# Attention score and transpose PSUM buffers re-laid in one 4096-column tensor, with two transpose slots

A Trainium2 kernel in raw Bass, reviewed for correctness before it was run.

## The reference

~~~python
import jax, jax.numpy as jnp
from jax import lax
import numpy as np
D_MODEL = 1024
BATCH = 1
SEQ = 512
DEPTH = 2
CTX_LEN = 256
GRID_W = 64
HEAD_DIM = 64
A_HEADS = 6
A_KV_HEADS = 2
B_HEADS = 6
B_KV_HEADS = 2
C_GROUPS = 4
C_GROUP_DIM = 64
A_Q = A_HEADS * HEAD_DIM
A_KV = A_KV_HEADS * HEAD_DIM
B_Q = B_HEADS * HEAD_DIM
B_KV = B_KV_HEADS * HEAD_DIM
C_WIDTH = C_GROUPS * C_GROUP_DIM
MIX_WIDTH = A_Q + B_Q + C_WIDTH
D_IN = A_Q + 2 * A_KV + B_Q + 2 * B_KV + C_WIDTH
WINDOW = 128
BLOCK = 128
D_FF = 2816
ROPE_THETA = 10000.0
NORM_EPS = 1e-6
N_MOD = 9
NEG_INF = -1e30
kernel_name = "hybrid_window_axial_fourier_macaron_dit"
def rms_norm(x, g):
    xf = x.astype(jnp.float32)
    y = xf * lax.rsqrt(jnp.mean(xf * xf, axis=-1, keepdims=True) + NORM_EPS)
    return (y * g.astype(jnp.float32)).astype(x.dtype)
def modulate(x, shift, scale):
    return x * (1 + scale) + shift
def swiglu(x, w_gate, w_up, w_down):
    return (jax.nn.silu(x @ w_gate) * (x @ w_up)) @ w_down
def axial_rope_angles(length):
    t = jnp.arange(length)
    row = (t // GRID_W).astype(jnp.float32)
    col = (t % GRID_W).astype(jnp.float32)
    half = HEAD_DIM // 2
    inv = ROPE_THETA ** (-jnp.arange(0, half, 2, dtype=jnp.float32) / half)
    return row[:, None] * inv, col[:, None] * inv
def _rotate_half(x, ang):
    n2 = x.shape[-1] // 2
    cos = jnp.cos(ang)[:, None, :]
    sin = jnp.sin(ang)[:, None, :]
    x1, x2 = x[..., :n2], x[..., n2:]
    return jnp.concatenate([x1 * cos - x2 * sin, x2 * cos + x1 * sin], axis=-1)
def apply_axial_rope(x, ang_row, ang_col):
    xf = x.astype(jnp.float32)
    half = HEAD_DIM // 2
    out = jnp.concatenate([_rotate_half(xf[..., :half], ang_row),
                           _rotate_half(xf[..., half:], ang_col)], axis=-1)
    return out.astype(x.dtype)
def split_mixer_inputs(u):
    bn, length = u.shape[:2]
    sizes = (A_Q, A_KV, A_KV, B_Q, B_KV, B_KV, C_WIDTH)
    idx = [int(i) for i in np.cumsum(sizes)[:-1]]
    qa, ka, va, qb, kb, vb, uf = jnp.split(u, idx, axis=-1)
    heads = lambda t: t.reshape(bn, length, -1, HEAD_DIM)
    return heads(qa), heads(ka), heads(va), heads(qb), heads(kb), heads(vb), uf
def window_attention_latent(q, k, v, k_ctx, v_ctx, sink):
    bn, length = q.shape[:2]
    nb = length // BLOCK
    g = A_HEADS // A_KV_HEADS
    span = BLOCK + 2 * WINDOW
    scale = HEAD_DIM ** -0.5
    qb = q.reshape(bn, nb, BLOCK, A_KV_HEADS, g, HEAD_DIM)
    pad = ((0, 0), (WINDOW, WINDOW), (0, 0), (0, 0))
    kp, vp = jnp.pad(k, pad), jnp.pad(v, pad)
    def band(t):
        return jnp.concatenate(
            [t[:, s:s + length].reshape(bn, nb, BLOCK, A_KV_HEADS, HEAD_DIM) for s in (0, BLOCK, 2 * BLOCK)],
            axis=2)
    kb, vb = band(kp), band(vp)
    s_band = jnp.einsum('bnqkgd,bnskd->bnkgqs', qb, kb, preferred_element_type=jnp.float32) * scale
    s_ctx = jnp.einsum('bnqkgd,bskd->bnkgqs', qb, k_ctx, preferred_element_type=jnp.float32) * scale
    qpos = jnp.arange(nb)[:, None, None] * BLOCK + jnp.arange(BLOCK)[None, :, None]
    kpos = jnp.arange(nb)[:, None, None] * BLOCK - WINDOW + jnp.arange(span)[None, None, :]
    valid = (jnp.abs(kpos - qpos) <= WINDOW) & (kpos >= 0) & (kpos < length)
    s_band = jnp.where(valid[None, :, None, None], s_band, NEG_INF)
    sink_l = jnp.broadcast_to(sink.astype(jnp.float32).reshape(1, 1, A_KV_HEADS, g, 1, 1),
                              s_band.shape[:-1] + (1,))
    p = jax.nn.softmax(jnp.concatenate([s_band, s_ctx, sink_l], axis=-1), axis=-1)
    lc = k_ctx.shape[1]
    p_band = p[..., :span].astype(v.dtype)
    p_ctx = p[..., span:span + lc].astype(v.dtype)
    o = (jnp.einsum('bnkgqs,bnskd->bnqkgd', p_band, vb)
         + jnp.einsum('bnkgqs,bskd->bnqkgd', p_ctx, v_ctx))
    return o.reshape(bn, length, A_Q)
def global_attention_latent(q, k, v, k_ctx, v_ctx):
    bn, length = q.shape[:2]
    nb = length // BLOCK
    g = B_HEADS // B_KV_HEADS
    scale = HEAD_DIM ** -0.5
    qb = q.reshape(bn, nb, BLOCK, B_KV_HEADS, g, HEAD_DIM).transpose(1, 0, 2, 3, 4, 5)
    def one_block(qblk):
        s_lat = jnp.einsum('bqkgd,bskd->bkgqs', qblk, k, preferred_element_type=jnp.float32) * scale
        s_ctx = jnp.einsum('bqkgd,bskd->bkgqs', qblk, k_ctx, preferred_element_type=jnp.float32) * scale
        p = jax.nn.softmax(jnp.concatenate([s_lat, s_ctx], axis=-1), axis=-1).astype(v.dtype)
        return (jnp.einsum('bkgqs,bskd->bqkgd', p[..., :length], v)
                + jnp.einsum('bkgqs,bskd->bqkgd', p[..., length:], v_ctx))
    o = lax.map(one_block, qb)
    return o.transpose(1, 0, 2, 3, 4, 5).reshape(bn, length, B_Q)
def ctx_attention(q, k, v, sink=None):
    bn, lc, hq, _ = q.shape
    hk = k.shape[2]
    g = hq // hk
    qg = q.reshape(bn, lc, hk, g, HEAD_DIM)
    s = jnp.einsum('bqkgd,bskd->bkgqs', qg, k, preferred_element_type=jnp.float32) * (HEAD_DIM ** -0.5)
    if sink is not None:
        sink_l = jnp.broadcast_to(sink.astype(jnp.float32).reshape(1, hk, g, 1, 1), s.shape[:-1] + (1,))
        s = jnp.concatenate([s, sink_l], axis=-1)
    p = jax.nn.softmax(s, axis=-1)[..., :lc].astype(v.dtype)
    o = jnp.einsum('bkgqs,bskd->bqkgd', p, v)
    return o.reshape(bn, lc, hq * HEAD_DIM)
def fourier_mix(u, w_four):
    bn, length = u.shape[:2]
    ug = u.astype(jnp.float32).reshape(bn, length, C_GROUPS, C_GROUP_DIM)
    f = jnp.fft.fft2(ug, axes=(1, 3), norm='ortho').real.astype(u.dtype)
    return jnp.einsum('blgc,gcd->blgd', f, w_four).reshape(bn, length, C_WIDTH)
def trunk_layer(h, hc, c, c_ctx, p, ang_row, ang_col, update_ctx):
    mod = (jax.nn.silu(c) @ p['w_ada'] + p['b_ada'])[:, None, :]
    mod_c = jax.nn.silu(c_ctx) @ p['w_ada'] + p['b_ada']
    s1, sc1, g1, s2, sc2, g2, s3, sc3, g3 = jnp.split(mod, N_MOD, axis=-1)
    s1c, sc1c, g1c, s2c, sc2c, g2c, s3c, sc3c, g3c = jnp.split(mod_c, N_MOD, axis=-1)
    h = h + 0.5 * g1 * swiglu(modulate(rms_norm(h, p['g_ffn1']), s1, sc1), p['w1_gate'], p['w1_up'], p['w1_down'])
    hc = hc + 0.5 * g1c * swiglu(modulate(rms_norm(hc, p['g_ffn1']), s1c, sc1c), p['w1_gate'], p['w1_up'], p['w1_down'])
    qa, ka, va, qb, kb, vb, uf = split_mixer_inputs(modulate(rms_norm(h, p['g_mix']), s2, sc2) @ p['w_in'])
    qa_c, ka_c, va_c, qb_c, kb_c, vb_c, uf_c = split_mixer_inputs(
        modulate(rms_norm(hc, p['g_mix']), s2c, sc2c) @ p['w_in'])
    qb, kb = rms_norm(qb, p['g_qn']), rms_norm(kb, p['g_kn'])
    qb_c, kb_c = rms_norm(qb_c, p['g_qn']), rms_norm(kb_c, p['g_kn'])
    qa, ka = apply_axial_rope(qa, ang_row, ang_col), apply_axial_rope(ka, ang_row, ang_col)
    qb, kb = apply_axial_rope(qb, ang_row, ang_col), apply_axial_rope(kb, ang_row, ang_col)
    o = jnp.concatenate([
        window_attention_latent(qa, ka, va, ka_c, va_c, p['sink']),
        global_attention_latent(qb, kb, vb, kb_c, vb_c),
        fourier_mix(uf, p['w_four']),
    ], axis=-1) @ p['w_out']
    h = h + g2 * o
    h = h + 0.5 * g3 * swiglu(modulate(rms_norm(h, p['g_ffn2']), s3, sc3), p['w2_gate'], p['w2_up'], p['w2_down'])
    if update_ctx:
        oc = jnp.concatenate([
            ctx_attention(qa_c, ka_c, va_c, p['sink']),
            ctx_attention(qb_c, kb_c, vb_c),
            fourier_mix(uf_c, p['w_four']),
        ], axis=-1) @ p['w_out']
        hc = hc + g2c * oc
        hc = hc + 0.5 * g3c * swiglu(modulate(rms_norm(hc, p['g_ffn2']), s3c, sc3c),
                                     p['w2_gate'], p['w2_up'], p['w2_down'])
    return h, hc
def setup_inputs(seed: int = 0) -> dict:
    key = jax.random.key(seed)
    ks = jax.random.split(key, 24)
    f32 = jnp.float32
    nrm = lambda k, shape, s: jax.random.normal(k, shape, f32) * s
    gain = lambda k, shape: 1.0 + 0.02 * jax.random.normal(k, shape, f32)
    D, L = DEPTH, D_MODEL
    return {
        'x': nrm(ks[0], (BATCH, SEQ, D_MODEL), 1.0),
        'c': nrm(ks[1], (BATCH, D_MODEL), 1.0),
        'ctx': nrm(ks[2], (BATCH, CTX_LEN, D_MODEL), 1.0),
        'c_ctx': nrm(ks[3], (D_MODEL,), 1.0),
        'w_ada': nrm(ks[4], (D, L, N_MOD * L), 0.5 * L ** -0.5),
        'b_ada': nrm(ks[5], (D, N_MOD * L), 0.01),
        'g_ffn1': gain(ks[6], (D, L)),
        'g_mix': gain(ks[7], (D, L)),
        'g_ffn2': gain(ks[8], (D, L)),
        'w_in': nrm(ks[9], (D, L, D_IN), L ** -0.5),
        'g_qn': gain(ks[10], (D, HEAD_DIM)),
        'g_kn': gain(ks[11], (D, HEAD_DIM)),
        'sink': nrm(ks[12], (D, A_HEADS), 0.5),
        'w_four': nrm(ks[13], (D, C_GROUPS, C_GROUP_DIM, C_GROUP_DIM), C_GROUP_DIM ** -0.5),
        'w_out': nrm(ks[14], (D, MIX_WIDTH, L), MIX_WIDTH ** -0.5),
        'w1_gate': nrm(ks[15], (D, L, D_FF), L ** -0.5),
        'w1_up': nrm(ks[16], (D, L, D_FF), L ** -0.5),
        'w1_down': nrm(ks[17], (D, D_FF, L), D_FF ** -0.5),
        'w2_gate': nrm(ks[18], (D, L, D_FF), L ** -0.5),
        'w2_up': nrm(ks[19], (D, L, D_FF), L ** -0.5),
        'w2_down': nrm(ks[20], (D, D_FF, L), D_FF ** -0.5),
        'g_final': gain(ks[21], (L,)),
    }
def reference(x, c, ctx, c_ctx, w_ada, b_ada, g_ffn1, g_mix, g_ffn2, w_in, g_qn, g_kn, sink, w_four,
              w_out, w1_gate, w1_up, w1_down, w2_gate, w2_up, w2_down, g_final):
    length = x.shape[1]
    ang_row, ang_col = axial_rope_angles(length)
    h, hc = x, ctx
    for l in range(DEPTH):
        p = {
            'w_ada': w_ada[l], 'b_ada': b_ada[l], 'g_ffn1': g_ffn1[l], 'g_mix': g_mix[l], 'g_ffn2': g_ffn2[l],
            'w_in': w_in[l], 'g_qn': g_qn[l], 'g_kn': g_kn[l], 'sink': sink[l], 'w_four': w_four[l],
            'w_out': w_out[l], 'w1_gate': w1_gate[l], 'w1_up': w1_up[l], 'w1_down': w1_down[l],
            'w2_gate': w2_gate[l], 'w2_up': w2_up[l], 'w2_down': w2_down[l],
        }
        h, hc = trunk_layer(h, hc, c, c_ctx, p, ang_row, ang_col, update_ctx=(l < DEPTH - 1))
    return rms_norm(h, g_final)
_drawn_inputs = setup_inputs
def setup_inputs(seed=0):
    import zlib
    import numpy as np
    out = dict(_drawn_inputs(seed))
    spreads = {}
    factors = {'ctx': 2.857,
     'b_ada': 5.073,
     'g_ffn1': 8.0,
     'g_mix': 8.0,
     'g_ffn2': 8.0,
     'g_qn': 8.0,
     'g_kn': 8.0,
     'sink': 8.0,
     'g_final': 2.748}
    for name, (base, spread) in spreads.items():
        noise = np.random.default_rng([zlib.crc32(name.encode()), seed]).standard_normal(out[name].shape)
        drawn = base * np.exp(spread * noise) if base else spread * noise
        out[name] = __import__('jax').numpy.asarray(drawn.astype(out[name].dtype))
    for name, factor in factors.items():
        out[name] = (out[name] * factor).astype(out[name].dtype)
    return out
~~~

## The kernel before

This version passed the check below.

Parts that the change does not touch are left out, as marked.

~~~python
from contextlib import ExitStack
import numpy as np
import concourse.bass as bass
from concourse import mybir
F32 = mybir.dt.float32
F32R = mybir.dt.float32r
BF16 = mybir.dt.bfloat16
ALU = mybir.AluOpType
ACT = mybir.ActivationFunctionType
AX = mybir.AxisListType
P = 128
D_MODEL, SEQ, CTX, DEPTH, D_FF = 1024, 512, 256, 2, 2816
GRID_W, HD, N_MOD = 64, 64, 9
NORM_EPS, NEG_INF, ROPE_THETA = 1e-6, -1e30, 10000.0
TOK = SEQ + CTX
KD = D_MODEL // P
NF = D_FF // P
GROUPS = 2
GF = NF // GROUPS
W_IN_TILES, W_OUT_TILES = 12, 8
FFN_TILES = 2 * NF + GROUPS * KD
SCALE = float(HD) ** -0.5
ADA_COLS = 384
ADA_UNITS = N_MOD * D_MODEL // ADA_COLS
UNITS_PER_STAGE = ADA_UNITS // 3
FIRST_UNITS = 6
UC = ADA_COLS // P
MODC = N_MOD * KD
KB, QB, KA, QA, VA, VB, UF = 0, (1, 2, 3), 4, (5, 6, 7), 8, 9, (10, 11)
ROPED = 8
P_RING, LAG = 3, 2
# ... lines 32 to 77 left out
def score_tiles(layer):
    blocks = 6 if layer < DEPTH - 1 else 4
    return [(b, kv, q, g) for b in range(2) for kv in range(2) for q in range(blocks) for g in range(3)]
def key_blocks(branch, q):
    if q >= 4:
        return []
    return list(range(max(0, q - 1), min(3, q + 1) + 1)) if branch == 0 else [0, 1, 2, 3]
def build(nc, x_t, ctx_t, c_cols, w_ada, b_ada, gains, g_final, qk_gain, sink, w_in, w_four, w_out,
# ... lines 86 to 89 left out
    with ctx:
        sem_of = {}
        def sem(name):
            sem_of[name] = ctx.enter_context(nc.semaphore(name))
# ... lines 94 to 125 left out
        vec_gate = sb("vec_gate", [P, 2, KD])
        row_max = sb("row_max", [P, 2])
        neg_max = sb("neg_max", [P, 4])
        row_sum = sb("row_sum", [P, 4])
# ... lines 130 to 152 left out
        qkl = sb("qkl", [P, 2, TOK], F32R, work + 18432)
        roped = sb("roped", [P, 2, TOK], F32, work + 24576)
        rot = sb("rot", [P, 2, SEQ], F32, work + 30720)
        ucos = sb("ucos", [P, 2, SEQ], F32, work + 34816)
        rope_tab = sb("rope_tab", [P, 2, SEQ], F32, work + 38912)
        un = sb("un", [P, 2, TOK], F32, work + 43008)
        uf = sb("uf", [P, 2, TOK], F32, work + 49152)
        pos_lat = sb("pos_lat", [P, 2, 4, SEQ], F32, work + 55296)
        pos_ctx = sb("pos_ctx", [P, 2, 2, CTX], F32, work + 71680)
        v1 = sb("v1", [P, 6, 2, 2 * P], F32, work + 75776)
        four = sb("four", [P, 2, 2 * P], F32, work + 88064)
        wf = sb("wf", [P, 2, P], F32, work + 90112)
        k2 = sb("k2", [P, 2, 2, TOK], F32R, work + 12288)
        q2 = sb("q2", [P, 2, 3, TOK], F32R, work + 24576)
        prob = sb("prob", [P, P_RING, TOK], F32, work + 43008)
        diag = sb("diag", [P, 2, 3, P], F32, work + 52224)
        pth = sb("pth", [P, 2, 6, 3 * P], F32R, work + 55296)
        ptl = sb("ptl", [P, 2, 6, 3 * P], F32R, work + 73728)
        corr = acc[:].rearrange("p (s n) -> p s n", s=2)
        osum = rstd[:].rearrange("p (s n) -> p s n", s=2)
        scratch = nc.dram_tensor("qk_parts", [8, 2, P, TOK], F32).ap()
        ring = [ctx.enter_context(nc.psum_tensor(f"ring{i}", [P, 1024], F32)) for i in range(2)]
        side = ctx.enter_context(nc.psum_tensor("side", [P, 1024], F32))
        bank = [ctx.enter_context(nc.psum_tensor(f"bank{i}", [P, 512], F32)) for i in range(2)]
        const_loaded, more_loaded = sem("const_loaded"), sem("more_loaded")
        h_loaded = sem("h_loaded")
        w_loaded = [sem("w_loaded_even"), sem("w_loaded_odd")]
        whi_ready, wlo_ready, mm_done = sem("whi_ready"), sem("wlo_ready"), sem("mm_done")
        consts_ready = sem("consts_ready")
        cond_ready, sink_ready = sem("cond_ready"), sem("sink_ready")
        ada_first_loaded = [sem(f"ada_first_loaded{i}") for i in range(4)]
        ada_loaded = sem("ada_loaded")
        ada_lat_done, ada_prod_done, ada_ctx_done = sem("ada_lat_done"), sem("ada_prod_done"), sem("ada_ctx_done")
        ada_turned, ada_red_done = sem("ada_turned"), sem("ada_red_done")
        ada_row_mm, ada_row_read, first_turned = sem("ada_row_mm"), sem("ada_row_read"), sem("first_turned")
        gate_ready = sem("gate_ready")
        silu_done, prod_done, ahi_done, alo_done = sem("silu_done"), sem("prod_done"), sem("ahi_done"), sem("alo_done")
        resid_done, sq_done, acc_done, ssq_ready = sem("resid_done"), sem("sq_done"), sem("acc_done"), sem("ssq_ready")
        std_done, inv_done, vec_ready = sem("std_done"), sem("inv_done"), sem("vec_ready")
        rdiag_lat, rdiag_ctx = sem("rdiag_lat"), sem("rdiag_ctx")
        rstd_lat, rstd_ctx = sem("rstd_lat"), sem("rstd_ctx")
        t1_ready, mod_done, x_ready = sem("t1_ready"), sem("mod_done"), sem("x_ready")
        pos_loaded = sem("pos_loaded")
        tab_loaded, wf_zeroed, wf_loaded = sem("tab_loaded"), sem("wf_zeroed"), sem("wf_loaded")
        evac_done, four_mm, four_ready = sem("evac_done"), sem("four_mm"), sem("four_ready")
# ... lines 198 to 203 left out
        stack_loaded = [sem("stack_loaded_even"), sem("stack_loaded_odd")]
        sc_done, max_done, nm_ready, exp_done = sem("sc_done"), sem("max_done"), sem("nm_ready"), sem("exp_done")
        tot_done, inv_ready, diag_done = sem("tot_done"), sem("inv_ready"), sem("diag_done")
        sink_exp_done = sem("sink_exp_done")
        p_turned, pth_done, pt_ready, pv_done = sem("p_turned"), sem("pth_done"), sem("pt_ready"), sem("pv_done")
        oadd_done = sem("oadd_done")
        corr_done, osum_done, ohi_done, olo_done = sem("corr_done"), sem("osum_done"), sem("ohi_done"), sem("olo_done")
        fhi_done, flo_done = sem("fhi_done"), sem("flo_done")
        out_ready, out_stored = sem("out_ready"), sem("out_stored")
        CONSTS = 11
        def slot_free(eng, r, i=None, first=0):
            if r < 2:
                return
            name, value = plan.release[r - 2]
            if i is None:
# ... lines 219 to 223 left out
        def tile_sizes(s):
            return ([KD] * (W_IN_TILES + W_OUT_TILES) if s["kind"] == "mix"
                    else ([KD] * 2 * GF + [GF] * KD) * GROUPS)
        NK = [nk for s in stages for nk in tile_sizes(s)]
        N_TILES = len(NK)
# ... lines 229 to 338 left out
        def _(pool):
            pool.memset(ones[:], 1.0).then_inc(consts_ready, 1)
            pool.memset(head_ones[:], 0.0).then_inc(consts_ready, 1)
            pool.memset(ident[:], 0.0).then_inc(consts_ready, 1)
            pool.memset(ident_b[:], 0.0).then_inc(consts_ready, 1)
            pool.memset(band_mask[:], 0.0).then_inc(consts_ready, 1)
# ... lines 345 to 378 left out
            for s in stages:
                layer, n, ow = s["layer"], s["n"], s["out_width"]
                if s["kind"] == "mix":
# ... lines 382 to 394 left out
                    def rest_out(k):
# ... lines 396 to 398 left out
                        pool.wait_ge(ohi_done, tr + 1)
                        pool.wait_ge(diag_done, s["scores"] + min(3 * k + 9, len(s["tiles"])))
                        if k >= 1:
                            pool.wait_ge(olo_done, tr)
                        pool.tensor_tensor(xl[here, 3 * b:3 * b + 3, cols], osum[here, k % 2].rearrange("p (g q) -> p g q", q=P),
                                           xh[here, 3 * b:3 * b + 3, cols].bitcast(F32), ALU.subtract).then_inc(olo_done, 1)
                    for i, (b, kv, q, g) in enumerate(s["tiles"]):
# ... lines 406 to 408 left out
                        if g == 0 and i >= 9:
                            rest_out(i // 3 - 3)
                            pool.wait_ge(olo_done, si // 3 - 2)
                        if g == 0 and i >= 6:
                            pool.wait_ge(pv_done, si // 3 - 1)
                        pool.wait_ge(inv_ready, si + 1)
                        pool.tensor_scalar(diag[:, i // 3 % 2, g], ident[:], row_inv[:, i % 8:i % 8 + 1], None,
                                           ALU.mult).then_inc(diag_done, 1)
# ... lines 417 to 429 left out
        def act_w_in(act, s, split_hi):
# ... lines 431 to 433 left out
            def round_qk(q):
                width = w_in_width(layer, q)
                act.wait_ge(rope_done, 2 * (q0 + q) + 2)
                if q0 + q >= 2:
                    act.wait_ge(stored[q % 2], 32 * ((q0 + q) // 2))
                act.activation(qkh[:, q % 2, 0:width], roped[:, q % 2, 0:width], ACT.Copy).then_inc(qhi_done, 1)
            def head_std(j):
                width = w_in_width(layer, j)
                act.wait_ge(bn_done, 4 * layer + j - KB + 1)
                if 4 * layer + j - KB >= 1:
                    act.wait_ge(unorm_done, 4 * layer + j - KB)
                act.activation(rstd[:, 0:width], side[:, 0:width], ACT.Sqrt, bias=eps[:], scale=1.0 / HD).then_inc(bstd_done, 1)
            def round_values(b):
                for half, (a, n_) in enumerate(((0, 4), (4, 2))):
# ... lines 448 to 452 left out
            for j in range(W_IN_TILES):
# ... lines 454 to 457 left out
                if j == 2:
                    act.wait_ge(four_mm, layer + 1)
                    act.activation(four[:].rearrange("p c n -> p (c n)"), bank[0][:, 0:4 * P], ACT.Copy).then_inc(four_ready, 1)
                if j == UF[1]:
                    round_values(0)
                act.wait_ge(mm_done, tt + 1)
                if j in UF:
                    act.activation(uf[:, j % 2, 0:width], ring[j % 2][:, 0:width], ACT.Copy).then_inc(evac_done, 1)
                else:
                    if j >= 2:
# ... lines 468 to 471 left out
                    else:
                        if j > KB:
                            head_std(j - 1)
                        act.activation(acc[:, 0:width], ring[j % 2][:, 0:width], ACT.Square).then_inc(evac_done, 1)
                    if j == QB[2] + 1:
                        head_std(QB[2])
# ... lines 478 to 481 left out
        def act_fourier(act, layer):
            for blk in (0, 2, 4):
                act.wait_ge(f1_done, 6 * layer + blk + 1)
                act.activation(v1[:, blk].rearrange("p c n -> p (c n)"), bank[0][:, 0:4 * P], ACT.Copy).then_inc(v1_even, 1)
            for c in range(2):
                wd = w_in_width(layer, UF[0])
                act.wait_ge(f2_done, 2 * layer + c + 1)
                act.activation(xh[:, 6 + c, 0:wd], side[:, 0:wd], ACT.Copy).then_inc(fhi_done, 1)
        @block.scalar
        def _(act):
            def split_hi(t, slot, nk):
# ... lines 493 to 496 left out
                if not isinstance(t, int) or t >= 2:
                    act.wait_ge(mm_done, t - 1)
                act.activation(whi[:, slot, 0:nk * P], raw[:, slot, 0:nk * P], ACT.Copy).then_inc(whi_ready, 1)
            def ada_products(u, ks):
                if ks[0] == 0:
                    act.wait_ge(ada_loaded, (u + 1) * 16)
                for k in ks:
                    if not isinstance(u, int) or u * KD + k >= 2:
                        act.wait_ge(ada_ctx_done, u * KD + (k - 1))
                    act.activation(ada_tmp[:, k % 2], ada_buf[:, k], ACT.Copy, scale=scond[:, 1, k:k + 1]).then_inc(ada_prod_done, 1)
            def square(n, d, width):
                if d >= 2:
                    act.wait_ge(acc_done, (KD - 1) * n + d - 1)
                act.activation(sq[:, d % 2, 0:width], h[:, d, 0:width], ACT.Square).then_inc(sq_done, 1)
            def norm(n, width, layer, stage):
# ... lines 512 to 514 left out
                blocks = width // P
                act.activation(rms[:, 0:blocks], side[:, 0:blocks], ACT.Sqrt, bias=eps[:], scale=1.0 / D_MODEL).then_inc(std_done, 1)
                if width == TOK:
                    act.wait_ge(inv_done, n + 1)
# ... lines 519 to 521 left out
                if layer is None:
                    return
                if stage != 1:
                    act.preload_act_table(ACT.Silu)
                act.wait_ge(vec_ready, 2 * (n + 1))
                for d in range(KD):
                    act.wait_ge(t1_ready, KD * n + d + 1)
                    for c, (a, b) in enumerate(spans(width)):
                        col = MODC * layer + 3 * KD * stage + d
                        last = act.activation(xh[:, d, a:b], t1[:, d % 4, a:b], ACT.Identity, bias=modv[:, c, col:col + 1])
# ... lines 532 to 536 left out
            for u in range(FIRST_UNITS):
                act.wait_ge(ada_row_mm, u + 1)
                if u >= 2:
                    act.wait_ge(first_turned, u - 1)
                act.activation(ada_rows[:, u % 2], bank[u % 2][0:2, 0:ADA_COLS], ACT.Copy).then_inc(ada_row_read, 1)
                if u == 0:
                    act.wait_ge(h_loaded, 32)
# ... lines 544 to 547 left out
            act.wait_ge(more_loaded, 16 * 5)
            act.activation(sinks8[:], sinks[:], ACT.Copy, scale=1.0 / SCALE).then_inc(sink_ready, 1)
            split_hi(0, 0, NK[0])
            norm(0, TOK, 0, 0)
            for s in stages:
                layer, n, width, ow = s["layer"], s["n"], s["width"], s["out_width"]
                t = s["t"]
                if s["kind"] == "mix":
                    act_w_in(act, s, split_hi)
                    tiles = s["tiles"]
                    for i in range(len(tiles) + LAG + 6):
                        if i == 2:
                            act_fourier(act, layer)
                        j = i - LAG
                        if 0 <= j < len(tiles):
                            b, kv, q, g = tiles[j]
                            sj, tr = s["scores"] + j, (s["scores"] + j) // 3
                            nb = len(key_blocks(b, q)) + 2
                            act.wait_ge(p_turned, sj + 1)
                            if g == 0 and j // 3 >= 2:
                                act.wait_ge(pv_done, tr - 1)
                            act.activation(pth[:, j // 3 % 2, 0:nb, g * P:(g + 1) * P],
                                           side[:, 0:nb * P].rearrange("p (n q) -> p n q", q=P), ACT.Copy).then_inc(pth_done, 1)
                        k = i - LAG - 5
                        if k >= 0 and k % 3 == 0 and k // 3 < len(tiles) // 3:
                            b, kv, q, g = tiles[k]
                            tr = s["scores"] // 3 + k // 3
                            here, there = slice(kv * HD, kv * HD + HD), slice((1 - kv) * HD, (1 - kv) * HD + HD)
                            act.wait_ge(pv_done, tr + 1)
                            act.activation(corr[here, k // 3 % 2], bank[0][there, 0:3 * P], ACT.Copy).then_inc(corr_done, 1)
                        if i < len(tiles):
                            b, kv, q, g = tiles[i]
                            si = s["scores"] + i
                            lo = SEQ - P * len(key_blocks(b, q))
                            act.wait_ge(nm_ready, si + 1)
                            if i == 2:
                                act.wait_ge(f1_done, 6 * (layer + 1))
                            if i >= P_RING:
                                act.wait_ge(p_turned, si - P_RING + 1)
                            act.activation(prob[:, i % P_RING, lo:TOK], ring[(s["r"] + W_IN_TILES + i) % 2][:, lo:TOK], ACT.Exp,
                                           bias=neg_max[:, i % 4:i % 4 + 1], scale=SCALE,
                                           accum_out=row_sum[:, i % 4:i % 4 + 1]).then_inc(exp_done, 1)
                            if b == 0:
                                sc = 6 * layer + 3 * kv + g
                                act.activation(sink_exp[:, i % 4:i % 4 + 1], sinks[:, sc:sc + 1], ACT.Exp,
                                               bias=neg_max[:, i % 4:i % 4 + 1], scale=1.0).then_inc(sink_exp_done, 1)
                        k = i - LAG - 6
                        if k >= 0 and k % 3 == 0 and k // 3 < len(tiles) // 3:
                            b, kv, q, g = tiles[k]
                            tr = s["scores"] // 3 + k // 3
                            here = slice(kv * HD, kv * HD + HD)
                            act.wait_ge(osum_done, tr + 1)
                            act.activation(xh[here, 3 * b:3 * b + 3, q * P:(q + 1) * P],
                                           osum[here, k // 3 % 2].rearrange("p (g q) -> p g q", q=P), ACT.Copy).then_inc(ohi_done, 1)
                    act.preload_act_table(ACT.Sqrt)
                    for d in range(W_OUT_TILES):
                        tt = t + W_IN_TILES + d + 1
                        split_hi(tt, tt % 2, NK[tt])
                        act.wait_ge(resid_done, s["resid"] + d + 1)
                        square(n + 1, d, ow)
                    norm(n + 1, stages[n + 1]["width"], layer, 2)
                    continue
                for g in range(GROUPS):
                    p0 = s["pairs"] + g * GF
                    def pair(tt, f, pi, nk_next, split=True, u=None):
# ... lines 613 to 617 left out
                        if not isinstance(pi, int) or pi > 0:
                            act.wait_ge(prod_done, pi)
                        act.activation(sil[:, 0:width], ring[0][:, 0:width], ACT.Silu).then_inc(silu_done, 1)
                        split_hi(tt + 2, 0, nk_next)
                        if u is not None:
                            ada_products(u, range(KD // 2, KD))
                        act.wait_ge(prod_done, pi + 1)
                        act.activation(ah[:, f, 0:width], atmp[:, 0:width], ACT.Copy).then_inc(ahi_done, 1)
                    u0, nu = plan.ada.get((n, g), (0, 0))
                    act.preload_act_table(ACT.Silu)
# ... lines 628 to 657 left out
        def dve_w_in(dve, s, split_lo):
# ... lines 659 to 681 left out
            def rest_values(b):
                for half, (a, n_) in enumerate(((0, 4), (4, 2))):
                    dve.wait_ge(vhi_done, 4 * layer + 2 * b + half + 1)
                    for kv, hi, lo in ((0, 0, HD), (1, 3 * HD, 2 * HD)):
                        last = dve.tensor_tensor(
                            v2[:, b, a:a + n_, lo:lo + HD],
                            bank[half][:, 0:n_ * P].rearrange("p (n f) -> p n f", f=P)[:, :, kv * HD:kv * HD + HD],
                            v2[:, b, a:a + n_, hi:hi + HD].bitcast(F32), ALU.subtract)
                    last.then_inc(v_ready, 1)
            for j in range(W_IN_TILES):
                if j > 0:
                    split_lo(t + j + 1, (t + j + 1) % 2, NK[t + j + 1])
# ... lines 694 to 696 left out
                    head_norm_rope(j - 1)
                if 0 <= j - 2 < ROPED:
                    rest_qk(j - 2)
            rest_values(1)
        def dve_fourier(dve, layer):
            for blk in (1, 3, 5):
                dve.wait_ge(f1_done, 6 * layer + blk + 1)
                dve.tensor_copy(v1[:, blk].rearrange("p c n -> p (c n)"), bank[1][:, 0:4 * P]).then_inc(v1_odd, 1)
            for c in range(2):
                wd = w_in_width(layer, UF[0])
                dve.wait_ge(fhi_done, 2 * layer + c + 1)
                dve.tensor_tensor(xl[:, 6 + c, 0:wd], side[:, 0:wd], xh[:, 6 + c, 0:wd].bitcast(F32), ALU.subtract).then_inc(flo_done, 1)
        def dve_attention(dve, s):
            layer, tiles = s["layer"], s["tiles"]
            sinks_before = len(tiles) // 2 and sum(len(score_tiles(l)) // 2 for l in range(layer))
            for i in range(len(tiles) + LAG + 6):
                if i == 2:
                    dve_fourier(dve, layer)
                if i < len(tiles):
                    b, kv, q, g = tiles[i]
                    si = s["scores"] + i
                    lo = SEQ - P * len(key_blocks(b, q))
                    dve.wait_ge(sc_done, si + 1)
                    dve.reduce_max(row_max[:, i % 2:i % 2 + 1], ring[(s["r"] + W_IN_TILES + i) % 2][:, lo:TOK], AX.X).then_inc(max_done, 1)
                    dve.wait_ge(max_done, si + 1)
                    m, nm = row_max[:, i % 2:i % 2 + 1], neg_max[:, i % 4:i % 4 + 1]
                    if b == 0:
                        if i == 0:
                            dve.wait_ge(sink_ready, 1)
                        sc = 6 * layer + 3 * kv + g
                        dve.tensor_scalar(nm, m, sinks8[:, sc:sc + 1], -SCALE, ALU.max, ALU.mult).then_inc(nm_ready, 1)
                    else:
                        dve.tensor_scalar(nm, m, -SCALE, None, ALU.mult).then_inc(nm_ready, 1)
                j = i - 1
                if 0 <= j < len(tiles):
                    b, kv, q, g = tiles[j]
                    sj = s["scores"] + j
                    tot = row_sum[:, j % 4:j % 4 + 1]
                    dve.wait_ge(exp_done, sj + 1)
                    if b == 0:
                        dve.wait_ge(sink_exp_done, sinks_before + j + 1)
                        dve.tensor_tensor(row_tot[:, j % 2:j % 2 + 1], tot, sink_exp[:, j % 4:j % 4 + 1], ALU.add).then_inc(tot_done, 1)
                        dve.wait_ge(tot_done, sinks_before + j + 1)
                        tot = row_tot[:, j % 2:j % 2 + 1]
                    if j >= 8:
                        dve.wait_ge(diag_done, sj - 7)
                    dve.reciprocal(row_inv[:, j % 8:j % 8 + 1], tot).then_inc(inv_ready, 1)
                j = i - LAG
                if 0 <= j < len(tiles):
                    b, kv, q, g = tiles[j]
                    sj = s["scores"] + j
                    nb = len(key_blocks(b, q)) + 2
                    dve.wait_ge(pth_done, sj + 1)
                    part = slice(g * P, (g + 1) * P)
                    dve.tensor_tensor(ptl[:, j // 3 % 2, 0:nb, part], side[:, 0:nb * P].rearrange("p (n q) -> p n q", q=P),
                                      pth[:, j // 3 % 2, 0:nb, part].bitcast(F32), ALU.subtract).then_inc(pt_ready, 1)
                k = i - LAG - 5
                if k >= 0 and k % 3 == 0 and k // 3 < len(tiles) // 3:
                    b, kv, q, g = tiles[k]
                    tr = s["scores"] // 3 + k // 3
                    here = slice(kv * HD, kv * HD + HD)
                    dve.wait_ge(corr_done, tr + 1)
                    if k >= 6:
                        dve.wait_ge(olo_done, tr - 1)
                    o = osum[here, k // 3 % 2]
                    dve.tensor_tensor(o, bank[0][here, 0:3 * P], corr[here, k // 3 % 2], ALU.add).then_inc(oadd_done, 1)
                    dve.wait_ge(oadd_done, tr + 1)
                    dve.tensor_tensor(o, o, bank[1][here, 0:3 * P], ALU.mult).then_inc(osum_done, 1)
        @block.vector
        def _(dve):
            def split_lo(t, slot, nk):
                dve.wait_ge(whi_ready, t + 1)
                dve.tensor_tensor(wlo[:, slot, 0:nk * P], raw[:, slot, 0:nk * P], whi[:, slot, 0:nk * P].bitcast(F32),
                                  ALU.subtract).then_inc(wlo_ready, 1)
            def ada_lat(u, ks):
                for k in ks:
# ... lines 773 to 781 left out
            def ada_reduce(u):
                dve.wait_ge(ada_turned, u + 1)
                for c in range(2):
                    dve.tensor_reduce(ada_sum[:, c], bank[c][:, 0:ADA_COLS].rearrange("p (n k) -> p n k", k=P), AX.X,
                                      ALU.add).then_inc(ada_red_done, 1)
                dve.wait_ge(ada_red_done, u * 4 + 4)
# ... lines 788 to 799 left out
            def norm(n, width, layer, stage, units):
# ... lines 801 to 817 left out
                if layer is None:
                    for d in range(KD):
                        dve.scalar_tensor_tensor(out=h[:, d, 0:SEQ], in0=h[:, d, 0:SEQ], scalar=gain_final[:, d:d + 1],
                                                 in1=side[:, 0:SEQ], op0=ALU.mult, op1=ALU.mult).then_inc(out_ready, 1)
                    return
                for d in range(KD + 1):
# ... lines 824 to 854 left out
            for s in stages:
# ... lines 856 to 866 left out
                for g in range(GROUPS):
                    p0 = s["pairs"] + g * GF
                    def pair(tt, f, pi, nk_next, split=True, u=None):
# ... lines 870 to 877 left out
                        dve.wait_ge(mm_done, tt + 2)
                        dve.tensor_tensor(atmp[:, 0:width], sil[:, 0:width], ring[1][:, 0:width], ALU.mult).then_inc(prod_done, 1)
                        dve.wait_ge(ahi_done, pi + 1)
                        dve.tensor_tensor(al[:, f, 0:width], atmp[:, 0:width], ah[:, f, 0:width].bitcast(F32),
# ... lines 882 to 909 left out
        def pe_mixer(pe, s, product, product_pair):
# ... lines 911 to 932 left out
            def fourier():
                for blk in range(6):
                    if blk < 2:
                        pe.wait_ge(v_ready, 4 * layer + 3 + blk)
                    elif blk % 2 == 0:
                        pe.wait_ge(v1_even, 3 * layer + blk // 2)
                    else:
                        pe.wait_ge(v1_odd, 3 * layer + blk // 2)
                    src = blk if blk < blocks else 0
                    for c in range(2):
                        last = pe.matmul(bank[blk % 2][:, c * 2 * P:(c + 1) * 2 * P], uf[:, c, src * P:(src + 1) * P], four[:, c],
                                         start=True, stop=True)
                    last.then_inc(f1_done, 1)
# ... lines 946 to 948 left out
                for c in range(2):
                    if c == 1:
                        pe.wait_ge(flo_done, 2 * layer + 1)
                    for tab, b0, nb, (lo, hi) in ((pos_lat, 0, 4, (0, SEQ)), (pos_ctx, 4, 2, (SEQ, TOK)))[:2 if blocks == 6 else 1]:
                        for m in range(nb):
                            for part in range(2):
                                last = pe.matmul(side[:, lo:hi], v1[:, b0 + m, c, part * P:(part + 1) * P], tab[:, part, m],
                                                 start=(m == 0 and part == 0), stop=(m == nb - 1 and part == 1))
                    last.then_inc(f2_done, 1)
            for j in range(W_IN_TILES):
                slot_free(pe, r + j)
                if j == 0:
                    slot_free(pe, r + 1)
                    product_pair(n, t, TOK)
                elif j > 1:
                    pe.wait_ge(wlo_ready, t + j + 1)
                    product(ring[j % 2], j % 2, KD, xh, xl, w_in_width(layer, j))
                if j == 1:
                    pe.wait_ge(wf_loaded, 64 * (layer + 1))
                    pe.wait_ge(more_loaded, 16 * 5)
                    for c in range(2):
                        for part in range(2):
                            o = (2 * c + part) * P
                            last = pe.matmul(bank[0][:, o:o + P], chan[:, part], wf[:, c], start=True, stop=True)
                    last.then_inc(four_mm, 1)
                if 0 <= j - 1 <= QB[2]:
                    head_squares(j - 1)
                if j == UF[0]:
                    turn_values(0)
            turn_values(1)
            t += W_IN_TILES
            r += W_IN_TILES
            def scores(i):
                b, kv, q, g = tiles[i]
                keys = key_blocks(b, q)
                lo = SEQ - P * len(keys)
                z = i // (len(tiles) // 4)
                out = ring[(r + i) % 2]
                slot_free(pe, r + i)
                if i % (len(tiles) // 4) == 0:
                    pe.wait_ge(stack_loaded[z % 2], 64 * (2 * layer + z // 2 + 1))
                query = q2[:, z % 2, g, q * P:(q + 1) * P]
                if keys:
                    k0 = keys[0] * P
                    edges = []
                    if b == 0:
                        if keys[0] == q - 1:
                            edges.append((0, lo))
                        if keys[-1] == q + 1:
                            edges.append((1, SEQ - P))
                    for part in range(2):
                        pe.matmul(out[:, lo:SEQ], query, k2[:, z % 2, part, k0:k0 + SEQ - lo], start=(part == 0),
                                  stop=(part == 1 and not edges))
                    for m, (e, col) in enumerate(edges):
                        pe.matmul(out[:, col:col + P], ident_b[:], band_mask[:, e], start=False, stop=(m == len(edges) - 1))
                for part in range(2):
                    last = pe.matmul(out[:, SEQ:TOK], query, k2[:, z % 2, part, SEQ:TOK], start=(part == 0), stop=(part == 1))
                last.then_inc(sc_done, 1)
            def turn_probs(i):
                b, kv, q, g = tiles[i]
                si = s["scores"] + i
                nb = len(key_blocks(b, q)) + 2
                lo = TOK - nb * P
                pe.wait_ge(exp_done, si + 1)
                if i >= 1:
                    pe.wait_ge(pt_ready, si)
                else:
                    pe.wait_ge(flo_done, 2 * layer + 2)
                for m in range(nb):
                    last = pe.transpose(side[:, m * P:(m + 1) * P], prob[:, i % P_RING, lo + m * P:lo + (m + 1) * P], ident[:])
                last.then_inc(p_turned, 1)
            def weigh_values(k, part):
                b, kv, q, g = tiles[3 * k]
                tr = s["scores"] // 3 + k
                keys = key_blocks(b, q) + [4, 5]
                if part == 0:
                    pe.wait_ge(pt_ready, s["scores"] + 3 * k + 3)
                    pe.wait_ge(v_ready, 4 * (layer + 1))
                    pe.wait_ge(diag_done, s["scores"] + 3 * k + 3)
                    if k >= 1:
                        pe.wait_ge(osum_done, tr)
                    pe.matmul(bank[1][:, 0:3 * P], ones[:], diag[:, k % 2].rearrange("p g q -> p (g q)"), start=True, stop=True)
                    return
                for m in range(len(keys) * (part - 1) // 3, len(keys) * part // 3):
                    for pt in (pth, ptl):
                        last = pe.matmul(bank[0][:, 0:3 * P], v2[:, b, keys[m], kv * P:(kv + 1) * P], pt[:, k % 2, m, :],
                                         start=(m == 0 and pt is pth), stop=(m == len(keys) - 1 and pt is ptl))
                if part == 3:
                    last.then_inc(pv_done, 1)
            for i in range(len(tiles) + LAG + 3):
                if i == 2:
# ... lines 1040 to 1053 left out
            for d in range(W_OUT_TILES):
                slot_free(pe, r + d)
                pe.wait_ge(wlo_ready, t + d + 1)
                product(ring[(r + d) % 2], d % 2, KD, xh, xl, s["out_width"], order=[6, 7, 0, 1, 2, 3, 4, 5],
                        k_wait=(lambda k: pe.wait_ge(flo_done if k == 6 else olo_done, ready[k]) if k in ready else None) if d == 0 else None)
        @block.tensor
        def _(pe):
            def product(out, slot, nk, xs_hi, xs_lo, width, done=None, k_wait=None, order=None):
                order = order or list(range(nk))
                for i, k in enumerate(order):
                    if k_wait:
                        k_wait(k)
                    w_h, w_l = whi[:, slot, k * P:(k + 1) * P], wlo[:, slot, k * P:(k + 1) * P]
                    for m, (w, x) in enumerate(((w_h, xs_hi), (w_h, xs_lo), (w_l, xs_hi))):
                        for a, b in spans(width):
                            last = pe.matmul(out[:, a:b], w, x[:, k, a:b], start=(i == 0 and m == 0),
# ... lines 1070 to 1091 left out
            def spread_rstd(n, width):
                pe.wait_ge(rdiag_lat, n + 1)
                pe.matmul(side[:, 0:SEQ], ones[:], rstd[:, 0:SEQ], start=True, stop=True).then_inc(rstd_lat, 1)
                if width == TOK:
                    pe.wait_ge(rdiag_ctx, n + 1)
                    pe.matmul(side[:, SEQ:TOK], ones[:], rstd[:, SEQ:TOK], start=True, stop=True).then_inc(rstd_ctx, 1)
            def ada_turn(u):
                pe.wait_ge(ada_lat_done, (u + 1) * KD)
# ... lines 1100 to 1127 left out
            for s in stages:
# ... lines 1129 to 1138 left out
                for g in range(GROUPS):
# ... lines 1140 to 1165 left out
                    def down(tt, slot):
                        pe.wait_ge(wlo_ready, tt + 1)
                        product(ring[slot], slot, GF, ah, al, width,
                                k_wait=lambda k: pe.wait_ge(alo_done, a0 + max(k + 1, GF - 2)) if k == 0 or k >= GF - 2 else None)
                    for u in range(2):
                        slot_free(pe, r + u)
# ... lines 1172 to 1213 left out
def kernel(**inputs):
# ... lines 1215 to 1223 left out
    arrays = {
# ... lines 1225 to 1231 left out
        "qk_gain": c(np.tile(np.stack([a["g_qn"], a["g_kn"]], 1).reshape(DEPTH * 2, HD), (1, 2)).T),
# ... lines 1233 to 1241 left out
    args = {k: nc.dram_tensor(k, v.shape, mybir.dt.from_np(v.dtype), kind="ExternalInput").ap() for k, v in arrays.items()}
    out = nc.dram_tensor("out", (P, KD, SEQ), F32, kind="ExternalOutput").ap()
# ... lines 1244 to 1247 left out
~~~

## The change

The change gives the transposed probabilities two PSUM slots, so that the tensor engine can turn tile i+1 while the scalar and vector engines still split tile i. To make room, all of PSUM becomes one tensor. During attention, two 768-column score slots and two 768-column transpose slots are packed into the six banks that `ring` and `side` held. Odd score tiles place the context keys before the latent keys, so that no matmul output crosses a bank. `turn_probs(i)` then waits for tile i-2 instead of tile i-1.

~~~diff
--- before.py
+++ after.py
@@ -170,11 +170,19 @@
         ptl = sb("ptl", [P, 2, 6, 3 * P], F32R, work + 73728)
         corr = acc[:].rearrange("p (s n) -> p s n", s=2)
         osum = rstd[:].rearrange("p (s n) -> p s n", s=2)
         scratch = nc.dram_tensor("qk_parts", [8, 2, P, TOK], F32).ap()
-        ring = [ctx.enter_context(nc.psum_tensor(f"ring{i}", [P, 1024], F32)) for i in range(2)]
-        side = ctx.enter_context(nc.psum_tensor("side", [P, 1024], F32))
-        bank = [ctx.enter_context(nc.psum_tensor(f"bank{i}", [P, 512], F32)) for i in range(2)]
+        psum = ctx.enter_context(nc.psum_tensor("psum", [P, 4096], F32))
+        ring = [psum[:, 0:1024], psum[:, 1024:2048]]
+        side = psum[:, 2048:3072]
+        bank = [psum[:, 3072:3584], psum[:, 3584:4096]]
+        score = [psum[:, 0:TOK], psum[:, TOK:2 * TOK]]
+        turned = [psum[:, 2 * TOK:3 * TOK], psum[:, 3 * TOK:4 * TOK]]
+        def score_cols(i, b, q):
+            n = P * len(key_blocks(b, q))
+            lat = slice(SEQ - n, SEQ) if i % 2 == 0 else slice(CTX, CTX + n)
+            context = slice(SEQ, TOK) if i % 2 == 0 else slice(0, CTX)
+            return lat, context, slice(min(lat.start, context.start), max(lat.stop, context.stop))
         const_loaded, more_loaded = sem("const_loaded"), sem("more_loaded")
         h_loaded = sem("h_loaded")
         w_loaded = [sem("w_loaded_even"), sem("w_loaded_odd")]
         whi_ready, wlo_ready, mm_done = sem("whi_ready"), sem("wlo_ready"), sem("mm_done")
@@ -566,9 +574,9 @@
                             act.wait_ge(p_turned, sj + 1)
                             if g == 0 and j // 3 >= 2:
                                 act.wait_ge(pv_done, tr - 1)
                             act.activation(pth[:, j // 3 % 2, 0:nb, g * P:(g + 1) * P],
-                                           side[:, 0:nb * P].rearrange("p (n q) -> p n q", q=P), ACT.Copy).then_inc(pth_done, 1)
+                                           turned[j % 2][:, 0:nb * P].rearrange("p (n q) -> p n q", q=P), ACT.Copy).then_inc(pth_done, 1)
                         k = i - LAG - 5
                         if k >= 0 and k % 3 == 0 and k // 3 < len(tiles) // 3:
                             b, kv, q, g = tiles[k]
                             tr = s["scores"] // 3 + k // 3
@@ -577,15 +585,15 @@
                             act.activation(corr[here, k // 3 % 2], bank[0][there, 0:3 * P], ACT.Copy).then_inc(corr_done, 1)
                         if i < len(tiles):
                             b, kv, q, g = tiles[i]
                             si = s["scores"] + i
-                            lo = SEQ - P * len(key_blocks(b, q))
+                            keys = score_cols(i, b, q)[2]
                             act.wait_ge(nm_ready, si + 1)
                             if i == 2:
                                 act.wait_ge(f1_done, 6 * (layer + 1))
                             if i >= P_RING:
                                 act.wait_ge(p_turned, si - P_RING + 1)
-                            act.activation(prob[:, i % P_RING, lo:TOK], ring[(s["r"] + W_IN_TILES + i) % 2][:, lo:TOK], ACT.Exp,
+                            act.activation(prob[:, i % P_RING, keys], score[i % 2][:, keys], ACT.Exp,
                                            bias=neg_max[:, i % 4:i % 4 + 1], scale=SCALE,
                                            accum_out=row_sum[:, i % 4:i % 4 + 1]).then_inc(exp_done, 1)
                             if b == 0:
                                 sc = 6 * layer + 3 * kv + g
@@ -714,11 +722,11 @@
                     dve_fourier(dve, layer)
                 if i < len(tiles):
                     b, kv, q, g = tiles[i]
                     si = s["scores"] + i
-                    lo = SEQ - P * len(key_blocks(b, q))
+                    keys = score_cols(i, b, q)[2]
                     dve.wait_ge(sc_done, si + 1)
-                    dve.reduce_max(row_max[:, i % 2:i % 2 + 1], ring[(s["r"] + W_IN_TILES + i) % 2][:, lo:TOK], AX.X).then_inc(max_done, 1)
+                    dve.reduce_max(row_max[:, i % 2:i % 2 + 1], score[i % 2][:, keys], AX.X).then_inc(max_done, 1)
                     dve.wait_ge(max_done, si + 1)
                     m, nm = row_max[:, i % 2:i % 2 + 1], neg_max[:, i % 4:i % 4 + 1]
                     if b == 0:
                         if i == 0:
@@ -747,9 +755,9 @@
                     sj = s["scores"] + j
                     nb = len(key_blocks(b, q)) + 2
                     dve.wait_ge(pth_done, sj + 1)
                     part = slice(g * P, (g + 1) * P)
-                    dve.tensor_tensor(ptl[:, j // 3 % 2, 0:nb, part], side[:, 0:nb * P].rearrange("p (n q) -> p n q", q=P),
+                    dve.tensor_tensor(ptl[:, j // 3 % 2, 0:nb, part], turned[j % 2][:, 0:nb * P].rearrange("p (n q) -> p n q", q=P),
                                       pth[:, j // 3 % 2, 0:nb, part].bitcast(F32), ALU.subtract).then_inc(pt_ready, 1)
                 k = i - LAG - 5
                 if k >= 0 and k % 3 == 0 and k // 3 < len(tiles) // 3:
                     b, kv, q, g = tiles[k]
@@ -980,11 +988,11 @@
             r += W_IN_TILES
             def scores(i):
                 b, kv, q, g = tiles[i]
                 keys = key_blocks(b, q)
-                lo = SEQ - P * len(keys)
+                lat, context, _ = score_cols(i, b, q)
                 z = i // (len(tiles) // 4)
-                out = ring[(r + i) % 2]
+                out = score[i % 2]
                 slot_free(pe, r + i)
                 if i % (len(tiles) // 4) == 0:
                     pe.wait_ge(stack_loaded[z % 2], 64 * (2 * layer + z // 2 + 1))
                 query = q2[:, z % 2, g, q * P:(q + 1) * P]
@@ -992,31 +1000,31 @@
                     k0 = keys[0] * P
                     edges = []
                     if b == 0:
                         if keys[0] == q - 1:
-                            edges.append((0, lo))
+                            edges.append((0, lat.start))
                         if keys[-1] == q + 1:
-                            edges.append((1, SEQ - P))
+                            edges.append((1, lat.stop - P))
                     for part in range(2):
-                        pe.matmul(out[:, lo:SEQ], query, k2[:, z % 2, part, k0:k0 + SEQ - lo], start=(part == 0),
+                        pe.matmul(out[:, lat], query, k2[:, z % 2, part, k0:k0 + P * len(keys)], start=(part == 0),
                                   stop=(part == 1 and not edges))
                     for m, (e, col) in enumerate(edges):
                         pe.matmul(out[:, col:col + P], ident_b[:], band_mask[:, e], start=False, stop=(m == len(edges) - 1))
                 for part in range(2):
-                    last = pe.matmul(out[:, SEQ:TOK], query, k2[:, z % 2, part, SEQ:TOK], start=(part == 0), stop=(part == 1))
+                    last = pe.matmul(out[:, context], query, k2[:, z % 2, part, SEQ:TOK], start=(part == 0), stop=(part == 1))
                 last.then_inc(sc_done, 1)
             def turn_probs(i):
                 b, kv, q, g = tiles[i]
                 si = s["scores"] + i
-                nb = len(key_blocks(b, q)) + 2
-                lo = TOK - nb * P
+                lat, context, _ = score_cols(i, b, q)
+                starts = [*range(lat.start, lat.stop, P), *range(context.start, context.stop, P)]
                 pe.wait_ge(exp_done, si + 1)
-                if i >= 1:
-                    pe.wait_ge(pt_ready, si)
-                else:
+                if i >= 2:
+                    pe.wait_ge(pt_ready, si - 1)
+                elif i == 0:
                     pe.wait_ge(flo_done, 2 * layer + 2)
-                for m in range(nb):
-                    last = pe.transpose(side[:, m * P:(m + 1) * P], prob[:, i % P_RING, lo + m * P:lo + (m + 1) * P], ident[:])
+                for m, a in enumerate(starts):
+                    last = pe.transpose(turned[i % 2][:, m * P:(m + 1) * P], prob[:, i % P_RING, a:a + P], ident[:])
                 last.then_inc(p_turned, 1)
             def weigh_values(k, part):
                 b, kv, q, g = tiles[3 * k]
                 tr = s["scores"] // 3 + k
~~~

## The check

The check is the build for the chip, then a run in the instruction-level simulator with its race detector on. The run must end, and the outputs must be finite and agree with the reference within bounds. The ways it can end:

A. it passes
B. a data race: two accesses to the same memory (SBUF, PSUM or DRAM) that nothing orders, a PSUM bank conflict among them
C. a semaphore race: a wait that different increments can meet, or an increment or clear that is not ordered with a wait and can change what the wait sees
D. deadlock or hang: instructions wait on each other for ever, whether the build finds the cycle, the simulator stops, or the run times out
E. NaN or inf turns up in an output or on the way
F. wrong values: finite, but they differ from the reference by more than the check allows
G. a read of memory that was never written or still holds another tile's data, or an access out of bounds
H. the build refuses the kernel: no space, an operand or instruction that the hardware rules do not allow, or a check of the builder such as low-precision accumulation
I. the chip stops the program with an error

## The review, before the run

**Bank map.** In the new `psum` tensor a bank is 512 columns.
- `score[0]` is columns 0–767: bank 0 and the lower half of bank 1.
- `score[1]` is 768–1535: the upper half of bank 1 and bank 2.
- `turned[0]` is 1536–2303: bank 3 and the lower half of bank 4.
- `turned[1]` is 2304–3071: the upper half of bank 4 and bank 5.

Each pair of double buffers therefore shares a bank. Before, `ring[0]` and `ring[1]` had banks of their own, and `side` had a single user at a time.

**Scores, bank 1 (least trusted).** An even tile puts its context in `slice(SEQ, TOK)`, psum 512–767. An odd tile uses `slice(0, CTX)` of `score[1]`, psum 768–1023. All 128 partitions are used.

Take tiles 0 and 1 (b=0, q=0, two key blocks). `scores(0)` raises `sc_done`, and DVE runs `reduce_max` over `score[0][:, 256:768]`, which reads bank 1. PE goes on to `scores(1)`. Its `slot_free(pe, r + 1)` looks two ring slots back, at the last W_IN tile, and says nothing about tile 0. Its context matmul writes bank 1 while DVE, and then the ACT `Exp`, read it.

In steady state `scores(i+1)` is held only by the release of tile i-1, so every trip repeats this. `reduce_max(1)` on DVE and `Exp(0)` on ACT are also unordered, and both read bank 1.

**Transposes, bank 4.** With q=1 a window tile has nb=5, so tile 4 fills `turned[0]` columns 0–639, which ends at psum 2175 in bank 4. `turn_probs(5)` starts at psum 2304, also bank 4. The new `pe.wait_ge(pt_ready, si - 1)` proves only that tiles up to 3 are read. ACT and DVE may still be reading tile 4.

The Trainium skill's PSUM page says that two engines in one bank and 32-partition quadrant collide even at disjoint columns, reads against reads included. It calls for semaphores by bank, not by address. A race detector that covers bank conflicts should report the first of these pairs.

**Byte-level ordering is sound.**
- `turned[i % 2]` is reused after tile i-2 is read: a `pt_ready` count of si-1 covers it.
- `turn_probs(0)` waits for `flo_done, 2 * layer + 2`, so Fourier has left `side`. Tile 1 follows in PE order.
- `turned[0]` overlaps `ring[1][512:]`. `scores(1)` waits for W_IN tile 11 before any turn is issued.
- W_OUT d=1 writes psum 1024 upward, over part of `turned[0]`. The last `weigh_values` waits for every `pt_ready` first.
- `score[i % 2]` agrees with ring parity: 12 W_IN tiles, 72 or 48 score tiles, 8 W_OUT tiles and 60 FFN tiles are all even.
- `prob` is still held by `p_turned, si - P_RING + 1`.

**Indices.**
- Odd `lat` is 256 to 256+n, which starts at bank 2. Every matmul and transpose output stays inside one bank.
- With no latent keys the union slices are 512:768 and 0:256, all written.
- `starts` lists latent blocks and then context blocks, matching `keys + [4, 5]`. The edge masks follow `lat.start` and `lat.stop - P`.

**Written bits.** Each two-part accumulation group, and its edge matmuls, finishes in PE order before another `start=True` hits that bank. No partial sum is lost. Finished data survives a bit clear, as the earlier four-group use of `bank[0]` already relied on.

**Semaphores and build.** Increment counts are unchanged and the one changed wait is looser, so there is no new deadlock. Total PSUM is still 16 KiB per partition, and slicing an AP again was already done elsewhere. The arithmetic is unchanged apart from the order of the row-sum terms.

The main way this passes is a detector that compares PSUM by bytes only.

Chances: A 0.20, B 0.72, C 0.01, D 0.01, E 0.01, F 0.02, G 0.01, H 0.01, I 0.01.

Forecast: B.

## The result

The version failed with a data race.

~~~text
PsumBankConflict: PSUM bank conflict (core 0): DVE READ(psum) and the earlier PE WRITE(psum) both use PSUM bank 1, partitions 0-31, and nothing orders them: the earlier instruction is PE instruction #3980 and engine DVE is only synchronized with PE instructions through #3975. Two engines may not access one 2048-byte PSUM bank within the same 32-partition quadrant at the same time, reads included and whether or not their bytes overlap (here partitions 0-127 on PE and 0-127 on DVE): the bank is one single-ported RAM per partition and the hardware does not arbitrate. On trn2 the NEFF runs to completion and NRT reports TRAINIUM_NC_ERROR_TYPE_PSUM_COLLISION (NRT_EXEC_COMPLETED_WITH_ERR, code 1004), a colliding read can return corrupted data and a colliding Activation or DVE write is mostly dropped; measured for every pairing of a PE write, an Activation read or write and a DVE read or write in one block, clean across quadrants and across banks. Order the two with a semaphore wait, or put them on different banks. (neuron-cc's scheduler fences such pairs, in a pass concourse does not run; Tile serializes the accesses to each PSUM bank.)
Prior Instruction I-14419 :  PE Matmult out=[dt.float32@psum_set+768:[[4096, 128], [1, 256]]] in=[dt.float32r@k2_112_set+1280:[[3072, 128], [1, 256]], dt.float32r@q2_113_set+768:[[4608, 128], [1, 128]]] start_tensor_calc=False stop_tensor_calc=True tile_size=(128, 128) tile_position=(0, 0)  update:S[sc_done]++1
Current Instruction I-6889 : DVE TensorReduce wait:S[sc_done]>=1 out=[dt.float32@row_max_74_set:[[2, 128], [1, 1]]] in=[dt.float32@psum_set+256:[[4096, 128], [1, 512]]] op=AluOpType.max axis=AxisListType.X  update:S[max_done]++1
~~~

## Why

**The pair the tool names.** The write is at `psum_set+768`, 256 columns, with `k2_112_set+1280` and `q2_113_set+768`. In `k2` (`[P, 2, 2, TOK]`) offset 1280 is part 1 plus `SEQ`, 768 + 512. In `q2` (`[P, 2, 3, TOK]`) offset 768 is z % 2 = 0, g=1, q=0. With `sc_done>=1` on the reader this is layer 0, tile 1 (b=0, kv=0, q=0, g=1): the last matmul of `pe.matmul(out[:, context], ...)`.

The read is `psum_set+256`, 512 columns, waiting for `sc_done>=1`. That is tile 0's `dve.reduce_max(..., score[i % 2][:, keys], AX.X)`. Tile 0 has key blocks 0 and 1, so `keys` is 256:768.

**Why they share a bank.** A bank is 512 fp32 columns. `score = [psum[:, 0:TOK], psum[:, TOK:2 * TOK]]` with `TOK` = 768 puts tile 0's context at 512–767 and tile 1's context at 768–1023. Both are bank 1, on all 128 partitions. The bytes are disjoint; the bank is not.

**Why nothing orders them.** In PE code order `scores(0)` raises `sc_done` to 1, and `scores(1)` follows. The only guard in the printed `scores` code for it is `slot_free(pe, r + 1)`, which consults `plan.release[r - 2]`, here the last W_IN tile. DVE waits for `sc_done` 1, which covers PE only through tile 0's last matmul. Tile 1 issues five matmuls: two latent parts, one edge for `keys[-1] == q + 1`, and two context parts. That fits the gap in the message between #3975 and #3980.

The same guard held before the change, but `ring0` and `ring1` then had separate banks. Waiting for the tile two back was enough there. The new layout keeps that distance and makes neighbouring slots share a bank.

**Further pairs from the same cause, not run.**
- `Exp` of tile 0 on ACT is unordered with both PE's tile 1 write and DVE's `reduce_max` of tile 1.
- The transposes meet in bank 4. `turned[0]` is 1536–2303 and `turned[1]` is 2304–3071, while `pe.wait_ge(pt_ready, si - 1)` lets tile i be turned as tile i-1 is read. A tile with more than four blocks in `turned[0]` reaches bank 4.

The tool stopped at the first report, so it settles neither.

**What is not at fault.** `score_cols` and the edge columns keep each score matmul inside one bank, and each 128-column transpose output at `m * P` stays inside one bank too. Merging PSUM into one tensor should be harmless by itself, since `ring`, `side` and `bank` keep their bank-aligned ranges.

**Repair.** None is shown. Bank-separate slots of 768 columns take two banks each. Two score slots, two transpose slots and the two `bank` tiles would need ten banks of eight, so both pairs cannot be double-buffered at this size.

The smallest repair with a run behind it is the old arrangement: scores in `ring[...]`, transposes in `side`, and `pe.wait_ge(pt_ready, si)` for i >= 1. That version passed; returning to it from here was not run.

A wait-only repair, also not run, would make `scores(i)` wait for `exp_done` of tile i-1 and restore `pt_ready, si`. `Exp` follows `nm_ready` and so `max_done`, so one wait covers both readers. It gives up the overlap of score tiles and of transposes, and the PE loop body is left out, so its freedom from deadlock is not settled.

## On a chip

Yes, it can do harm on a chip whenever the two accesses overlap in time. The Trainium skill's PSUM page measures this pairing, a PE write against a VectorE read in one bank and quadrant at disjoint columns: the hardware does not arbitrate, the run completes with status 1004, and the read can return wrong data. This kernel itself was not run on a chip.

## The review in hindsight

The review was right, down to the pair. The deciding step was mapping the slots to banks ("`score[0]` is columns 0–767: bank 0 and the lower half of bank 1") and then asking what `scores(1)` waits for: "looks two ring slots back, at the last W_IN tile, and says nothing about tile 0". The tool reports exactly that PE write against `reduce_max` of tile 0 in bank 1.

It also kept byte-level ordering apart from bank-level ordering. By reading, the first holds, which makes the change look complete; the run stopped too early to test it. Its main doubt, a detector that compares bytes only, is answered by the message: "whether or not their bytes overlap".

Its further pairs (ACT against DVE in bank 1, PE against the readers in bank 4) follow from the code but were not reached by the run.

## What to carry to other kernels

When PSUM buffers are repacked, write out the bank range of every slot (a bank is 512 fp32 columns) and look for two slots in one bank. A double buffer whose slots share a bank and a 32-partition quadrant needs ordering against every other engine that touches the neighbouring tile, beyond the wait on the tile two back, because different engines collide per bank and 32-partition quadrant even at disjoint columns. Count banks rather than bytes when deciding whether another slot fits: four 768-column slots fill six banks by bytes but need eight to stay apart.
